# A change to a kernel

A Trainium2 kernel in Tile for eight cores. Each change is traced through the code before it is run; then its result is given, and at the end why.

## The inputs

From the reference program:

~~~python
D_MODEL = 1024
BATCH = 1
SEQ = 128
DEPTH = 2
DEC_BATCH = 1
DEC_SEQ = 256
PAST_LEN = 128
GRID_W = 64
N_MIXERS = 2
N_HYENA_LAYERS = (DEPTH + 1) // 2
N_ATTN_LAYERS = DEPTH // 2
SHORT_CONV = 3
FILTER_HIDDEN = 64
N_BANDS = 16
POS_EMB_DIM = 1 + 2 * N_BANDS
DECAY_TARGET = 1e-2
FAST_DECAY_PCT = 0.3
SLOW_DECAY_PCT = 1.5
N_HEADS = 16
HEAD_DIM = D_MODEL // N_HEADS
WIN_ROWS = 8
WIN_COLS = 16
Q_BLOCK = 128
N_GROUPS = 4
EXPERTS_PER_GROUP = 4
N_EXPERTS = N_GROUPS * EXPERTS_PER_GROUP
TOP_K = 2
D_EXPERT = 512
DEEPNORM_ALPHA = (2 * DEPTH) ** 0.25
DEEPNORM_BETA = (8 * DEPTH) ** -0.25
LN_EPS = 1e-5
kernel_name = 'hybrid_hyena_natten_hmoe_diffusion_step'
~~~

The reference program's inputs, by name, type and shape, before any split over the cores:

~~~text
x_prompt: bfloat16 [1, 128, 1024]
x_sample: bfloat16 [1, 256, 1024]
cache_k: bfloat16 [1, 1, 16, 128, 64]
cache_v: bfloat16 [1, 1, 16, 128, 64]
c: bfloat16 [1, 1024]
c_ctx: bfloat16 [1024]
w_ada: bfloat16 [2, 1024, 6144]
b_ada: bfloat16 [2, 6144]
ln_g: bfloat16 [2, 2, 1024]
ln_b: bfloat16 [2, 2, 1024]
hy_w_in: bfloat16 [1, 1024, 3072]
hy_b_in: bfloat16 [1, 3072]
hy_conv_w: bfloat16 [1, 3, 3072]
hy_conv_b: bfloat16 [1, 3072]
hy_f_w1: bfloat16 [1, 33, 64]
hy_f_b1: bfloat16 [1, 64]
hy_f_w2: bfloat16 [1, 64, 64]
hy_f_b2: bfloat16 [1, 64]
hy_f_w3: bfloat16 [1, 64, 2048]
hy_f_freq: bfloat16 [1, 64]
hy_decay: bfloat16 [1, 2048]
hy_d: bfloat16 [1, 1024]
hy_w_out: bfloat16 [1, 1024, 1024]
hy_b_out: bfloat16 [1, 1024]
na_w_qkv: bfloat16 [1, 1024, 3072]
na_b_qkv: bfloat16 [1, 3072]
na_rpb: bfloat16 [1, 16, 15, 31]
na_w_out: bfloat16 [1, 1024, 1024]
na_b_out: bfloat16 [1, 1024]
moe_w_group: bfloat16 [2, 1024, 4]
moe_b_group: bfloat16 [2, 4]
moe_w_expert: bfloat16 [2, 1024, 16]
moe_b_expert: bfloat16 [2, 16]
moe_w_up: bfloat16 [2, 16, 1024, 1024]
moe_w_down: bfloat16 [2, 16, 512, 1024]
~~~

## The kernel

This version passes the check below. Parts that the changes do not touch are left out, as marked.

~~~python
import math
import numpy as np
import ml_dtypes
import concourse.bass as bass
from concourse import mybir
BF = mybir.dt.bfloat16
F32 = mybir.dt.float32
I32 = mybir.dt.int32
ALU = mybir.AluOpType
ACTF = mybir.ActivationFunctionType
AX = mybir.AxisListType
E8 = ("core_a", "core_b", "hbm")
# ... lines 13 to 30 left out
def _consts():
    cS, sS = _dft(256)
    cP, sP = _dft(128)
# ... lines 34 to 43 left out
    ident = np.eye(128)
    q = np.arange(128)[:, None] % 64
    k = np.arange(256)[None, :] % 64
    st = np.clip(q - 8, 0, 48)
# ... lines 48 to 64 left out
def kernel(tc, ins, outs):
    nc = tc.nc
    ins = {k: v[:] for k, v in ins.items()}
    V, A, P, T, S = nc.vector, nc.scalar, nc.gpsimd, nc.tensor, nc.sync
# ... lines 69 to 72 left out
    with (
        tc.sbuf_pool(name="wts", bufs=1) as W,
        tc.sbuf_pool(name="act", bufs=1) as B,
# ... lines 76 to 83 stand in the diff
        pidP = P.partition_id()
        def own(n):
            return bass.ds(pid * n, n)
# ... lines 87 to 90 left out
        def exchange(out, in_, stream=None, **kw):
            with tc.collective(replica_groups=G8, shared_outs=[out], sems=1, stream=stream) as cc:
                (r,) = cc.sems
                inc = cc.remote_dma_broadcast_einops(out, in_, remote_sem=r, **kw)
                cc.wait_inc(r, inc, acquire=[out])
        def ps(shape, dt=F32, pool=None, nm="ps"):
            pool = pool or PC
            return pool.tile(shape, dt, name=nm, tag="x")
        ident_t = W.tile([128, 128], BF, name="ident")
        ident = ident_t[:]
        prA = B.tile([18, 128], BF, name="prA")
        prF = B.tile([4, 128], BF, name="prF")
# ... lines 103 to 105 left out
        wadaB = [W.tile([128, 8, 512], BF, name=f"wadaB{l}", tag="wadaB") for l in range(2)]
        wsrc = [ins["w_ada"][l].rearrange("(t p) n -> p t n", p=128) for l in range(2)]
        featT = B.tile([33, 384], F32, name="featT", tag="mr")
        fw1 = B.tile([33, 64], BF, name="fw1")
        fw2 = B.tile([64, 64], BF, name="fw2")
        fw3 = B.tile([64, 2, 128], BF, name="fw3")
# ... lines 112 to 118 stand in the diff
        ones = B.tile([128, 128], BF, name="ones")
        onesm = B.tile([128, 128], BF, name="onesm")
        S.dma_start(out=prA[0:8], in_=ins["c"][0].rearrange("(t p) -> t p", p=128))
# ... lines 122 to 127 stand in the diff
            out=decb[:],
            in_=ins["hy_decay"][0].rearrange("(a n) -> a n", a=2)[:, ownA(128)][None].to_broadcast([128, 2, 128]),
# ... lines 130 to 145 stand in the diff
            chain.append(i)
# ... lines 147 to 153 stand in the diff
        R_BIN, R_CW, R_CB = 0, 3, 12
        P.dma_start(out=csm[:], in_=cs_d[:])
        P.dma_start(out=prZ[0:3], in_=ins["hy_b_in"][0].rearrange("(a n) -> a n", a=3)[:, ownP(128)])
        P.dma_start(out=prZ[3:12], in_=ins["hy_conv_w"][0].rearrange("j (a n) -> (j a) n", a=3)[:, ownP(128)])
        P.dma_start(out=prZ[12:15], in_=ins["hy_conv_b"][0].rearrange("(a n) -> a n", a=3)[:, ownP(128)])
        P.dma_start(out=fw2[:], in_=ins["hy_f_w2"][0])
        P.dma_start(out=fw3[:], in_=ins["hy_f_w3"][0].rearrange("k (a n) -> k a n", a=2)[:, :, ownP(128)])
        P.dma_start(out=drow[:], in_=ins["hy_d"][:, ownP(128)])
        R_LNG, R_LNB, R_HBO, R_NBO, R_QKV, R_AB0, R_AB1 = 0, 32, 64, 72, 80, 83, 87
        win = W.tile([128, 8, 3, 128], BF, name="win", tag="win")
# ... lines 164 to 173 left out
        S.dma_start(out=prB[0:32], in_=ins["ln_g"].rearrange("l s (t p) -> (l s t) p", p=128))
        S.dma_start(out=prB[32:64], in_=ins["ln_b"].rearrange("l s (t p) -> (l s t) p", p=128))
        S.dma_start(out=prB[64:72], in_=ins["hy_b_out"][0].rearrange("(t p) -> t p", p=128))
        S.dma_start(out=prB[72:80], in_=ins["na_b_out"][0].rearrange("(t p) -> t p", p=128))
        S.dma_start(out=prB[80:83], in_=ins["na_b_qkv"][0].rearrange("(a n) -> a n", a=3)[:, own(128)])
        S.dma_start(out=prB[83:87], in_=ins["b_ada"][0, 2048:6144][own(512)].rearrange("(j p) -> j p", p=128))
        S.dma_start(out=prB[87:89], in_=ins["b_ada"][1, 0:2048][own(256)].rearrange("(j p) -> j p", p=128))
        S.dma_start(out=prB[89:93], in_=ins["b_ada"][1, 2048:6144][own(512)].rearrange("(j p) -> j p", p=128))
        big(wadaB[0], wsrc[0][:, :, 2048:6144][:, :, own(512)], 2)
        dft = W.tile([128, 2560], BF, name="dft", tag="dft")
        load(dft[:], dft_d[:])
        F_S = dft[:, 0:1024].rearrange("p (i t k) -> p i t k", i=2, t=2)
# ... lines 186 to 194 stand in the diff
                ins["na_rpb"][0, :, 4:11][bass.ds(pid * 2 + h, 1)].rearrange("h a b -> (h a) b"),
            )
        wr = [B.tile([128, 8, 20], BF, name=f"wr{l}") for l in range(2)]
        br = [B.tile([1, 20], BF, name=f"br{l}") for l in range(2)]
        def load_router(l):
            small(wr[l][:, :, 0:4], ins["moe_w_group"][l].rearrange("(t p) n -> p t n", p=128))
# ... lines 201 to 206 left out
        wup = [W.tile([128, 2, 8, 1024], BF, name=f"wup{l}", tag=f"wup{l}") for l in range(2)]
        wdn = [W.tile([128, 2, 4, 1024], BF, name=f"wdn{l}", tag="wdn") for l in range(2)]
        def load_up(l, e):
            big(wup[l][:, e], ins["moe_w_up"][l, e].rearrange("(t p) n -> p t n", p=128), 8)
        def load_dn(l):
# ... lines 212 to 219 stand in the diff
        big(wadaB[1], wsrc[1][:, :, 2048:6144][:, :, own(512)], 4)
        wqkv = W.tile([128, 8, 3, 128], BF, name="wqkv", tag="win")
        for a in (1, 0, 2):
            load(
                wqkv[:, :, a],
                ins["na_w_qkv"][0].rearrange("(t p) (a n) -> p t a n", p=128, a=3)[:, :, a, own(128)],
            )
        kc = B.tile([128, 2, 64], BF, name="kc")
        small(kc[:], ins["cache_k"][0, 0][own(2)].rearrange("h t d -> t h d"))
        vc = B.tile([128, 2, 64], BF, name="vc")
        small(vc[:], ins["cache_v"][0, 0][own(2)].rearrange("h t d -> t h d"))
# ... lines 231 to 236 stand in the diff
                src = bass.AP(tensor=rpd, offset=(h * 7 - r + 3) * 8128 + 63, ap=[[126, 64], [8128, 4], [1, 64]])
                small(
                    bias[64 * (r % 2) : 64 * (r % 2) + 64, h, r // 2].rearrange("p (a b) -> p a b", a=4), src
                )
        big(wout[1], ins["na_w_out"][0].rearrange("(t p) n -> p t n", p=128), 8)
        load_up(1, 0)
        load_up(1, 1)
        load_dn(1)
# ... lines 245 to 257 stand in the diff
        pfc = B.tile([64, 4], F32, name="pfc")
        pzc = B.tile([128, 15], F32, name="pzc")
        pcb = B.tile([128, 96], F32, name="pcb")
# ... lines 261 to 269 stand in the diff
        def ada(l, parts):
            J = sum((2, 4)[q] for q in parts)
            pm = ps([128, J, 2], nm="pm")
            j0 = 0
            for q in parts:
# ... lines 275 to 294 left out
        def lncol(base, l, s_):
            o = base + (l * 2 + s_) * 8
            return pcb[:, o : o + 8]
# ... lines 298 to 309 left out
        def alpha_cols(name, l, s_):
            a = B.tile([128, 2, 8], F32, name=f"al{name}")
            P.tensor_scalar_mul(a[:, 0], lncol(R_LNG, l, s_), ALPHA)
            P.tensor_scalar_mul(a[:, 1], lncol(R_LNB, l, s_), ALPHA)
            return a[:, 0], a[:, 1]
        def mod(l, c):
            return mods[l][:, :, c]
        def bc(col, n):
# ... lines 318 to 332 stand in the diff
                        T.transpose(px[:, k, 128 * t : 128 * t + 128], x3[:, tt, c : c + 128], ident)
                s.px.append(px)
        fsc = B.tile([64, 1], F32, name="fsc")
        def sin_layer(pre, brow_, out, i):
            arg = B.tile([64, 384], F32, name=f"arg{i}", tag="yrP")
            V.tensor_scalar(arg[:], pre, pfc[:, brow_ : brow_ + 1], fsc[:], ALU.add, ALU.mult)
# ... lines 339 to 342 left out
        def filter_taps(t):
            p3 = ps([128, 256], nm="p3")
            T.matmul(p3[:], h2[:, 128 * t : 128 * t + 128], fw3[:].rearrange("k a n -> k (a n)"), start=True, stop=True)
            hh = Q.tile([128, 256], F32, name="hh")
            V.tensor_tensor(hh[:], p3[:], dec[t][:], ALU.mult)
            if t != 1:
                V.tensor_tensor(hh[0:1, 0:128], hh[0:1, 0:128], drow[:], ALU.add)
            V.tensor_tensor(hs[:, t], hh[:, 0:128], hh[:, 128:256], ALU.add)
            V.tensor_tensor(hd[:, t], hh[:, 128:256], hh[:, 0:128], ALU.subtract)
        def filter_spectrum(f):
            pk = ps([128, 2, 128], nm="pk")
            for i, src in enumerate((hs, hd)):
                if f < 2:
                    for t in range(2):
                        T.matmul(pk[:, i], F_S[:, i, t, 128 * f : 128 * f + 128], src[:, t], start=(t == 0), stop=(t == 1))
                else:
                    T.matmul(pk[:, i], F_P[:, i], src[:, 2], start=True, stop=True)
            sc = 1.0 / 256 if f < 2 else 1.0 / 128
            A.mul(out=K1[:, f], in_=pk[:], mul=sc)
            A.mul(out=K2[:, f, 0], in_=pk[:, 1], mul=-sc)
            A.mul(out=K2[:, f, 1], in_=pk[:, 0], mul=sc)
        cf, ag = [None, None], [None, None]
        cq, lc = [None, None], []
# ... lines 366 to 369 left out
        kcT = B.tile([128, 128], BF, name="kcT")
        def prologue():
            ppA = ps([128, 18], BF, nm="ppA")
            T.transpose(ppA[:], prA[:], ident[0:18, 0:18])
            V.tensor_copy(pa_[:], ppA[:])
            sct = B.tile([128, 16], F32, name="sct")
            A.activation(out=sct[:], in_=pa_[:, 0:16], func=ACTF.Tanh, scale=0.5)
# ... lines 377 to 398 stand in the diff
                dec[t] = d
            A.preload_act_table_set("silu_and_others")
            for a in (2, 1, 0):
                for j in range(3):
                    i = 3 * j + a
                    P.tensor_scalar_mul(dg[:, i], ident, pzc[:, R_CW + i : R_CW + i + 1])
# ... lines 405 to 423 stand in the diff
            cf[0] = ln_mod("f0", lncol(R_LNG, 0, 0), lncol(R_LNB, 0, 0), mod(0, 4), mod(0, 3))
            ag[0] = alpha_cols("f0", 0, 0)
# ... lines 426 to 524 stand in the diff
            vb = t([128, 8, 2 * n], BF, "vb")
            v1 = t([128, 8, n], BF, "v1")
# ... lines 527 to 533 stand in the diff
            mean = t([128, n], BF, "mean")
            msq, var = t([128, n], F32, "msq"), t([128, n], F32, "var")
            y, w, rstd = t([128, n], F32, "y0"), t([128, n], F32, "w0"), t([128, n], BF, "rstd")
            A.copy(out=mean[:], in_=pst[:, 0:n])
            A.activation(out=msq[:], in_=pst[:, 0:n], func=ACTF.Square)
# ... lines 539 to 550 stand in the diff
            V.tensor_tensor(h[:], gv[:], bn(rstd), ALU.mult)
            V.tensor_tensor(h[:], h[:], bc(b, n), ALU.add)
            s.h, s.v1, s.rstd, s.nn = h, v1, rstd, nn
            s.bn = bn
        def residual(s, g, b):
            n = s.n
            P.tensor_tensor(s.nn[:], s.v1[:], s.bn(s.rstd), ALU.mult)
            Rr = B.tile([128, 8, n], BF, name="Rr", tag=f"Rr{s.nm}")
            tmp = B.tile([128, 8, n], BF, name="Rt", tag=f"Rt{s.nm}")
            P.tensor_tensor(tmp[:], s.nn[:], bc(g, n), ALU.mult)
            P.tensor_tensor(Rr[:], tmp[:], bc(b, n), ALU.add)
            s.Rr = Rr
        def gather(s):
            n = s.n
# ... lines 565 to 586 stand in the diff
            L = ps([n, 20], nm="L")
            for k in range(8):
                T.matmul(L[:], h[:, k], wr[l][:, k], start=(k == 0), stop=False)
            T.matmul(L[:], ones[0:1, 0:n], br[l][:], start=False, stop=True)
# ... lines 591 to 619 left out
        def comb_rows(s):
            n = s.n
            cd = B.tile([n, 2, 8, n], BF, name="cd", tag=f"cd{s.nm}")
            for e in range(2):
                P.tensor_tensor(cd[:, e], ident[0:n, None, 0:n].to_broadcast([n, 8, n]), s.cw[:, :, e : e + 1].to_broadcast([n, 8, n]), ALU.mult)
            pcbb = ps([128, 2, s.N], nm="pcbb")
            for e in range(2):
                T.matmul(pcbb[:, e], ones[0:n, :], cd[:, e].rearrange("p r i -> p (r i)"), start=True, stop=True)
            s.cb = B.tile([128, 2, s.N], BF, name="cb", tag=f"cb{s.nm}")
# ... lines 629 to 635 stand in the diff
            def scale(e, j0):
                for j in range(j0, j0 + J):
                    V.tensor_tensor(hid[:, e, j], hid[:, e, j], s.cb[:, e], ALU.mult)
            def gate(e, j0, pab):
                th = Q.tile([128, J, N], F32, name="th", tag="th")
                A.activation(out=th[:], in_=pab[:, 0], func=ACTF.Tanh, scale=0.5)
# ... lines 642 to 651 left out
            for e in range(2):
                for j0 in range(0, 4, J):
# ... lines 654 to 664 left out
                    if c_ == 3:
                        comb_rows(s)
                        have = True
                        for a in late:
                            scale(*a)
                        yield 0.4, 0.0, True
# ... lines 671 to 680 stand in the diff
                o = ysa[:, q, :, f0 : f0 + G].rearrange("p r f i -> p f r i")
                src = pd[:].rearrange("p f (r i) -> p f r i", r=8)
                if (f0 // G) % 2:
                    A.copy(out=o, in_=src)
                else:
                    V.tensor_copy(o, src)
# ... lines 687 to 689 left out
            for q in range(pieces):
                for f0 in range(0, F, G):
# ... lines 692 to 694 left out
                    for g in range(G):
                        c = 128 * (F * q + f0 + g)
                        for e in range(2):
                            for j in range(4):
                                T.matmul(pd[:, g], wdn[l][:, e, j, c : c + 128], hid[:, e, j], start=(e + j == 0), stop=(e == 1 and j == 3))
                    if prev:
# ... lines 701 to 721 stand in the diff
                b = pcb[:, R_QKV + a : R_QKV + a + 1]
                qk[a] = B.tile([128, N], BF, name="qk", tag=f"qk{s.nm}{a}")
                if a == 0:
# ... lines 725 to 757 stand in the diff
                    T.matmul(pt[:, c], pr[:, 128 * c : 128 * c + 128], dgn[:], start=True, stop=True)
                pts = Q.tile([128, nk, 128], BF, name=f"pts{w}")
                if h:
# ... lines 761 to 794 stand in the diff
            kvv = kvA[:].rearrange("p r (a h d) -> p r a h d", a=2, h=2)
# ... lines 796 to 806 stand in the diff
                for k in range(4):
                    T.transpose(pf[:, 128 * k : 128 * k + 128], s.h[:, 4 * half + k], ident)
                if half:
# ... lines 810 to 821 stand in the diff
        def layer1_cols2():
            late[1](V)
            lc.extend(
                [
                    ln_mod("f1", lncol(R_LNG, 1, 0), lncol(R_LNB, 1, 0), mod(1, 4), mod(1, 3)),
                    ln_mod("q", lncol(R_LNG, 0, 1), lncol(R_LNB, 0, 1), mod(1, 1), mod(1, 0)),
                ]
            )
            P.tensor_tensor(bgq_t[:], mod(1, 2), c2(pcb[:, R_NBO : R_NBO + 8]), ALU.mult)
# ... lines 831 to 843 stand in the diff
            st = [[0.0, False, g] for g in gens]
            while st:
                ready = [x for x in st if x[0] <= now + 1e-9]
                if not ready:
                    now = min(x[0] for x in st)
                    continue
                ready.sort(key=lambda x: x[1])
                x = ready[0]
                try:
                    pe, lat, bulk = next(x[2])
                except StopIteration:
                    st.remove(x)
                    continue
                now += pe
                x[0], x[1] = now + lat, bulk
# ... lines 859 to 862 stand in the diff
~~~

## The check

Each version is built for the chip and then run in the instruction-level simulator with its race detector on. The run must end, and the outputs must be finite and agree with the reference within bounds. A version can fail by a data race, a semaphore race, a deadlock, NaN or inf, wrong values, a read of memory that it has not written, or a refusal by the build. The simulator fills memory that was never written with NaN and refuses most reads of bytes that still belong to an earlier tile. Tile gives a tile its slot at its first write; tiles of one tag take their slots in the order in which the code first writes them, while other ready work may be reordered; a deadlock over slots is found when the kernel is built.

## Change 1, to the kernel above

~~~diff
--- before.py
+++ after.py
@@ -76,8 +76,7 @@
         tc.sbuf_pool(name="rot", bufs=2) as Q,
         tc.psum_pool(name="psM", bufs=3) as PM,
         tc.psum_pool(name="psC", bufs=3) as PC,
-        tc.psum_pool(name="psS", bufs=1) as PFS,
-        tc.psum_pool(name="psP", bufs=1) as PFP,
+        tc.psum_pool(name="psF", bufs=2) as PF,
     ):
         pid = S.partition_id()
         pidA = A.partition_id()
@@ -112,7 +111,7 @@
         csm = B.tile([128, 4], F32, name="csm")
         drow = B.tile([1, 128], BF, name="drow")
         decb = B.tile([128, 2, 128], BF, name="decb")
-        x3 = B.tile([128, 3, 1024], BF, name="x3", tag="yrS")
+        x3 = W.tile([128, 3, 1024], BF, name="x3", tag="wup1")
         prZ = B.tile([15, 128], BF, name="prZ")
         prB = B.tile([128, 128], BF, name="prB")
         rp = B.tile([14, 128], BF, name="rp")
@@ -122,6 +121,9 @@
         A.dma_start(out=ident_t[:], in_=id_d[:])
         S.dma_start(out=prA[8:16], in_=ins["c_ctx"].rearrange("(t p) -> t p", p=128))
         A.dma_start(out=prA[16:18], in_=ins["b_ada"][0][ownA(256)].rearrange("(j p) -> j p", p=128))
+        P.dma_start(out=prF[0:1, 0:64], in_=ins["hy_f_b1"])
+        P.dma_start(out=prF[1:2, 0:64], in_=ins["hy_f_b2"])
+        P.dma_start(out=prF[2:3, 0:64], in_=ins["hy_f_freq"])
         for h in range(2):
             S.dma_start(out=wadaA[0][:, 4 * h : 4 * h + 4], in_=wsrc[0][:, 4 * h : 4 * h + 4, own(256)])
         A.dma_start(
@@ -130,16 +132,13 @@
         )
         A.preload_act_table_set("exp_and_others")
         S.dma_start(out=featT[:], in_=feat_d[:])
-        A.dma_start(out=prF[0:1, 0:64], in_=ins["hy_f_b1"])
         S.dma_start(out=fw1[:], in_=ins["hy_f_w1"][0])
-        A.dma_start(out=prF[1:2, 0:64], in_=ins["hy_f_b2"])
-        A.dma_start(out=prF[2:3, 0:64], in_=ins["hy_f_freq"])
         V.memset(prB[:], 0.0)
         V.memset(rp[:], 0.0)
         V.memset(ones[:], 1.0)
         V.memset(onesm[:], 1.0 / 1024)
         chain = []
-        def load(out, in_, depth=3):
+        def load(out, in_, depth=4):
             i = S.dma_start(out=out, in_=in_)
             if len(chain) >= depth:
                 tc.add_manual_dep(i.ins, chain[-depth].ins.name, SYNC, reason="pace")
@@ -147,7 +146,7 @@
             return i
         def small(out, in_):
             return S.dma_start(out=out, in_=in_)
-        def big(out, in_, parts, depth=3):
+        def big(out, in_, parts, depth=4):
             n = out.shape[1] // parts
             for i in range(parts):
                 load(out[:, n * i : n * i + n], in_[:, n * i : n * i + n], depth=depth)
@@ -186,9 +185,10 @@
         I_S = dft[:, 1024:2048].rearrange("p (i t k) -> p i t k", i=2, t=2)
         F_P = dft[:, 2048:2304].rearrange("p (i k) -> p i k", i=2)
         I_P = dft[:, 2304:2560].rearrange("p (i k) -> p i k", i=2)
-        xo = [B.tile([32, 1024], BF, name="xoS", tag="yfS"), B.tile([16, 1024], BF, name="xoP", tag="yfP")]
-        small(xo[0][:], ins["x_sample"][0][own(32)])
-        small(xo[1][:], ins["x_prompt"][0][own(16)])
+        xo = {c: B.tile([16, 1024], BF, name=f"xo{c}", tag=f"yf{c}") for c in "PAB"}
+        small(xo["P"][:], ins["x_prompt"][0][own(16)])
+        small(xo["A"][:], ins["x_sample"][0, 0:128][own(16)])
+        small(xo["B"][:], ins["x_sample"][0, 128:256][own(16)])
         for h in range(2):
             small(
                 rp[7 * h : 7 * h + 7, 48:79],
@@ -212,8 +212,6 @@
             for e in range(2):
                 big(wdn[l][:, e], ins["moe_w_down"][l, e].rearrange("(t p) n -> p t n", p=128), 4)
         load_up(0, 0)
-        rpd = nc.dram_tensor("rpd", [14, 64 * 127], BF)
-        load(rpd[:].rearrange("a (c n) -> a c n", n=127), rp[:, None, 0:127].to_broadcast([14, 64, 127]))
         load_up(0, 1)
         load_dn(0)
         big(wadaA[1], wsrc[1][:, :, own(256)], 2)
@@ -231,6 +229,8 @@
         maskt = B.tile([128, 256], BF, name="maskt")
         small(maskt[:], mask_d[:])
         load_router(1)
+        rpd = nc.dram_tensor("rpd", [14, 64 * 127], BF)
+        load(rpd[:].rearrange("a (c n) -> a c n", n=127), rp[:, None, 0:127].to_broadcast([14, 64, 127]))
         bias = B.tile([128, 2, 2, 256], BF, name="bias")
         for h in range(2):
             for r in range(4):
@@ -245,13 +245,14 @@
         ST = []
         class Stream:
             pass
-        for i, (nm, n, x_t) in enumerate((("S", 32, (0, 1)), ("P", 16, (2,)))):
+        for nm in "PAB":
             s = Stream()
-            s.i, s.nm, s.n, s.N, s.xt = i, nm, n, 8 * n, x_t
-            s.pf = (PFS, PFP)[i]
+            s.i, s.nm, s.n, s.N = int(nm == "P"), nm, 16, 128
             ST.append(s)
-        sS, sP = ST
-        order = (sP, sS)
+        sP, sA, sB = ST
+        hS, hP = Stream(), Stream()
+        hS.i, hS.nm, hS.N, hS.xt = 0, "S", 256, (0, 1)
+        hP.i, hP.nm, hP.N, hP.xt = 1, "P", 128, (2,)
         mods = [B.tile([128, 2, 6, 8], F32, name=f"mods{l}") for l in range(2)]
         scond = B.tile([128, 2, 8], BF, name="scond")
         pa_ = B.tile([128, 18], F32, name="pa_")
@@ -261,9 +262,9 @@
         sc0 = B.tile([128, 2, 8], F32, name="sc0")
         dg = B.tile([128, 9, 128], BF, name="dg")
         zp = {}
-        for s in order:
+        for s in (hP, hS):
             for a in range(3):
-                z = B.tile([128, s.N + 2], BF, name=f"zp{s.nm}{a}", tag=f"qk{s.nm}{a}")
+                z = B.tile([128, s.N + 2], BF, name=f"zp{s.nm}{a}")
                 V.memset(z[:, 0:1], 0.0)
                 V.memset(z[:, s.N + 1 : s.N + 2], 0.0)
                 zp[s.nm, a] = z
@@ -318,15 +319,15 @@
             return col[:, :, None].to_broadcast([128, 8, n])
         hs = B.tile([128, 3, 128], BF, name="hs")
         hd = B.tile([128, 3, 128], BF, name="hd")
-        K1 = B.tile([128, 3, 2, 128], BF, name="K1")
-        K2 = B.tile([128, 3, 2, 128], BF, name="K2")
+        K1 = B.tile([128, 3, 2, 128], BF, name="K1", tag="ysA")
+        K2 = B.tile([128, 3, 2, 128], BF, name="K2", tag="yrA")
         h1 = B.tile([64, 384], F32, name="h1")
         h2 = B.tile([64, 384], BF, name="h2")
         dec = {}
         def x_transposed(s):
             s.px = []
             for half in range(2):
-                px = ps([128, 4, s.N], BF, nm="px", pool=PM if s is sP else (PFS, PFP)[half])
+                px = ps([128, 4, s.N], BF, nm="px", pool=PM if s is hP else PF)
                 for k in range(4):
                     for t, tt in enumerate(s.xt):
                         c = 128 * (4 * half + k)
@@ -377,22 +378,22 @@
             V.tensor_scalar(sct[:], sct[:], 0.5, 0.5, ALU.mult, ALU.add)
             V.tensor_tensor(scond[:].rearrange("p c t -> p (c t)"), sct[:], pa_[:, 0:16], ALU.mult)
             spreadA = ada(0, (0,))
-            ppF = ps([64, 4], BF, nm="ppF")
-            T.transpose(ppF[:], prF[:, 0:64], ident[0:4, 0:4])
-            ppZ = ps([128, 16], BF, nm="ppZ")
-            T.transpose(ppZ[:, 0:15], prZ[:], ident[0:15, 0:15])
             fw1f = B.tile([33, 64], F32, name="fw1f")
             V.tensor_copy(fw1f[:], fw1[:])
             p1 = ps([64, 384], nm="p1")
             T.matmul(p1[:], fw1f[:], featT[:], start=True, stop=True)
+            ppF = ps([64, 4], BF, nm="ppF")
+            T.transpose(ppF[:], prF[:, 0:64], ident[0:4, 0:4])
             V.tensor_copy(pfc[:], ppF[:])
             V.tensor_scalar_mul(fsc[:], pfc[:, 2:3], 1.0 / TWO_PI)
+            ppZ = ps([128, 16], BF, nm="ppZ")
+            T.transpose(ppZ[:, 0:15], prZ[:], ident[0:15, 0:15])
             V.tensor_copy(pzc[:], ppZ[:, 0:15])
             dabs = B.tile([128, 256], F32, name="dabs")
             dfl = decb[:].rearrange("p a n -> p (a n)")
             V.scalar_tensor_tensor(dabs[:], dfl, -1.0, dfl, ALU.mult, ALU.max)
             for t in (2, 0, 1):
-                d = B.tile([128, 256], F32, name=f"dec{t}", tag="vbS" if t == 0 else f"dec{t}")
+                d = B.tile([128, 256], F32, name=f"dec{t}")
                 A.activation(out=d[:], in_=dabs[:], func=ACTF.Exp, scale=csm[:, t : t + 1])
                 if t != 1:
                     P.tensor_scalar_mul(d[:, 128:256], d[:, 128:256], csm[:, 3:4])
@@ -405,19 +406,20 @@
             sin_layer(p1[:], 0, h1[:], 0)
             fw2f = B.tile([64, 64], F32, name="fw2f")
             V.tensor_copy(fw2f[:], fw2[:])
-            x_transposed(sP)
+            x_transposed(hP)
             p2 = ps([64, 384], nm="p2")
             T.matmul(p2[:], fw2f[:], h1[:], start=True, stop=True)
-            x_transposed(sS)
+            x_transposed(hS)
             spreadA(V)
             V.tensor_scalar_add(sc0[:], mod(0, 1), 1.0)
-            modulate_x(sP)
+            modulate_x(hP)
             sin_layer(p2[:], 1, h2[:], 1)
-            modulate_x(sS)
+            modulate_x(hS)
         def prologue2():
             ppB = ps([128, 128], BF, nm="ppB")
             T.transpose(ppB[:], prB[:], ident)
-            V.tensor_copy(pcb[:], ppB[:, 0:96])
+            V.tensor_scalar_mul(pcb[:, 0:32], ppB[:, 0:32], 0.375)
+            V.tensor_copy(pcb[:, 32:96], ppB[:, 32:96])
             late.append(ada(0, (1,)))
         def prologue3():
             late[0](V)
@@ -426,99 +428,118 @@
             ag[1] = alpha_cols("f1", 1, 0)
             aq[:] = alpha_cols("q", 0, 1)
         def modulate_x(s):
-            s.xm = B.tile([128, 8, s.N], BF, name=f"xm{s.nm}", tag=f"hid{s.nm}")
+            s.xm = [
+                B.tile([128, 4, s.N], BF, name=f"xm{s.nm}{h}", tag=f"hT{'AB'[h]}" if s is hS else f"xmP{h}") for h in range(2)
+            ]
             for k in range(4):
                 sc, sh = sc0[:, s.i, k : k + 1], mods[0][:, s.i, 0, k : k + 1]
-                V.tensor_scalar(s.xm[:, k], s.px[0][:, k], sc, sh, ALU.mult, ALU.add)
+                V.tensor_scalar(s.xm[0][:, k], s.px[0][:, k], sc, sh, ALU.mult, ALU.add)
                 sc, sh = sc0[:, s.i, 4 + k : 5 + k], mods[0][:, s.i, 0, 4 + k : 5 + k]
-                A.activation(out=s.xm[:, 4 + k], in_=s.px[1][:, k], func=ACTF.Identity, scale=sc, bias=sh)
+                A.activation(out=s.xm[1][:, k], in_=s.px[1][:, k], func=ACTF.Identity, scale=sc, bias=sh)
         def first_residual(s):
             n = s.n
-            xoT = B.tile([128, 8, n], F32, name=f"xoT{s.nm}", tag="dec1" if s is sS else "dec2")
+            xoT = B.tile([128, 8, n], F32, name=f"xoT{s.nm}", tag=f"xoT{s.nm}")
             pxo = ps([128, 8, n], BF, nm="pxo")
             for k in range(8):
-                T.transpose(pxo[:, k], xo[s.i][:, 128 * k : 128 * k + 128], ident[0:n, 0:n])
+                T.transpose(pxo[:, k], xo[s.nm][:, 128 * k : 128 * k + 128], ident[0:n, 0:n])
             A.mul(out=xoT[:], in_=pxo[:], mul=ALPHA)
             gb = B.tile([128, 8], F32, name=f"gb{s.nm}")
             P.tensor_tensor(gb[:], mods[0][:, s.i, 2], pcb[:, R_HBO : R_HBO + 8], ALU.mult)
             s.Rr = B.tile([128, 8, n], BF, name=f"Rr0{s.nm}", tag=f"Rr{s.nm}")
             P.tensor_tensor(s.Rr[:], xoT[:], bc(gb[:], n), ALU.add)
-        def hyena(s):
-            N, i = s.N, s.i
-            nt = N // 128
-            fs = (0, 1) if s is sS else (2,)
-            def zmm(a):
-                pz = ps([128, N], pool=PM, nm="pz")
+        def hyena():
+            def zmm(s, a):
+                pz = ps([128, s.N], pool=PM, nm="pz")
                 for k in range(8):
-                    T.matmul(pz[:], win[:, k, a], s.xm[:, k], start=(k == 0), stop=(k == 7))
+                    T.matmul(pz[:], win[:, k, a], s.xm[k // 4][:, k % 4], start=(k == 0), stop=(k == 7))
                 bcol = pzc[:, R_BIN + a : R_BIN + a + 1]
-                if s is sP:
-                    V.tensor_scalar(zp[s.nm, a][:, 1 : N + 1], pz[:], bcol, None, ALU.add)
+                z = zp[s.nm, a][:, 1 : s.N + 1]
+                if s is hP:
+                    V.tensor_scalar(z, pz[:], bcol, None, ALU.add)
                 else:
-                    A.activation(out=zp[s.nm, a][:, 1 : N + 1], in_=pz[:], func=ACTF.Identity, bias=bcol)
-            def conv(a):
-                pcv = ps([128, N], pool=PM, nm="pcv")
+                    A.activation(out=z, in_=pz[:], func=ACTF.Identity, bias=bcol)
+            def conv(s, a):
+                pcv = ps([128, s.N], pool=PM, nm="pcv")
                 for j in range(3):
-                    T.matmul(pcv[:], dg[:, 3 * j + a], zp[s.nm, a][:, j : j + N], start=(j == 0), stop=(j == 2))
+                    T.matmul(pcv[:], dg[:, 3 * j + a], zp[s.nm, a][:, j : j + s.N], start=(j == 0), stop=(j == 2))
                 return pcv, pzc[:, R_CB + a : R_CB + a + 1]
-            zmm(2)
-            yield (1.7 if s is sS else 1.4), 0.0, False
-            zmm(1)
-            pcv, cb = conv(2)
-            vs = B.tile([128, N], F32, name=f"vs{s.nm}", tag=f"cb{s.nm}")
-            A.activation(out=vs[:], in_=pcv[:], func=ACTF.Identity, bias=cb)
-            if s is sP:
-                filter_taps(2)
-            yield (1.4 if s is sS else 0.8), 0.0, False
-            zmm(0)
-            pcv, cb = conv(1)
-            u = B.tile([128, N], BF, name=f"u{s.nm}")
-            V.scalar_tensor_tensor(u[:], pcv[:], cb, vs[:], ALU.add, ALU.mult)
-            if s is sP:
-                filter_spectrum(2)
-                filter_taps(0)
-                filter_taps(1)
-                prologue2()
-            yield (1.4 if s is sS else 1.4), 0.4, False
-            pu = ps([128, nt, 128], BF, nm="pu")
-            for t in range(nt):
-                T.transpose(pu[:, t], u[:, 128 * t : 128 * t + 128], ident)
-            ut = B.tile([128, nt, 128], BF, name=f"ut{s.nm}")
-            V.tensor_copy(ut[:], pu[:])
-            pcv, cb = conv(0)
-            x0s = B.tile([128, N], F32, name=f"x0{s.nm}", tag=f"cd{s.nm}")
-            A.activation(out=x0s[:], in_=pcv[:], func=ACTF.Identity, bias=cb)
-            yield 0.5, 0.2, False
-            AB = B.tile([128, len(fs), 2, 2, 128], BF, name=f"AB{s.nm}")
-            for fi, f in enumerate(fs):
-                pU = ps([128, 2, 128], nm="pU")
-                for i_ in range(2):
-                    for t in range(nt):
-                        Fm = F_S[:, i_, t, 128 * f : 128 * f + 128] if s is sS else F_P[:, i_]
-                        T.matmul(pU[:, i_], Fm, ut[:, t], start=(t == 0), stop=(t == nt - 1))
-                V.tensor_tensor(AB[:, fi, 0], pU[:], K1[:, f], ALU.mult)
-                V.tensor_tensor(AB[:, fi, 1], pU[:], K2[:, f], ALU.mult)
-            if s is sP:
-                filter_spectrum(0)
-                filter_spectrum(1)
-            else:
-                A.preload_act_table_set("exp_and_others")
-            yield 0.4, 0.7, False
-            py = ps([128, N], pool=s.pf, nm="py")
-            cnt, tot = 0, 4 * len(fs)
-            for fi in range(len(fs)):
-                for i_ in range(2):
-                    for h in range(2):
-                        Im = I_S[:, i_, fi] if s is sS else I_P[:, i_]
-                        T.matmul(py[:], AB[:, fi, i_, h], Im, start=(cnt == 0), stop=(cnt == tot - 1))
-                        cnt += 1
-            yx = B.tile([128, 8, s.n], BF, name=f"yx{s.nm}")
-            V.tensor_tensor(yx[:].rearrange("p r i -> p (r i)"), py[:], x0s[:], ALU.mult)
-            s.mix_in = yx
-            yield (1.0 if s is sS else 0.4), 0.3, False
+            def conv_v(s):
+                pcv, cb = conv(s, 2)
+                s.vs = B.tile([128, s.N], F32, name=f"vs{s.nm}", tag="ysB" if s is hS else "ysP")
+                A.activation(out=s.vs[:], in_=pcv[:], func=ACTF.Identity, bias=cb)
+            def conv_u(s):
+                pcv, cb = conv(s, 1)
+                s.u = B.tile([128, s.N], BF, name=f"u{s.nm}")
+                V.scalar_tensor_tensor(s.u[:], pcv[:], cb, s.vs[:], ALU.add, ALU.mult)
+            def turn(s):
+                nt = s.N // 128
+                pu = ps([128, nt, 128], BF, nm="pu")
+                for t in range(nt):
+                    T.transpose(pu[:, t], s.u[:, 128 * t : 128 * t + 128], ident)
+                s.ut = B.tile([128, nt, 128], BF, name=f"ut{s.nm}")
+                V.tensor_copy(s.ut[:], pu[:])
+            def conv_x0(s):
+                pcv, cb = conv(s, 0)
+                s.x0 = B.tile([128, s.N], F32, name=f"x0{s.nm}", tag="yrB" if s is hS else "x0P")
+                A.activation(out=s.x0[:], in_=pcv[:], func=ACTF.Identity, bias=cb)
+            def spectrum(s):
+                nt = s.N // 128
+                fs = (0, 1) if s is hS else (2,)
+                s.AB = B.tile([128, len(fs), 2, 2, 128], BF, name=f"AB{s.nm}", tag="hidA" if s is hS else "hidB")
+                for fi, f in enumerate(fs):
+                    pU = ps([128, 2, 128], nm="pU")
+                    for i_ in range(2):
+                        for t in range(nt):
+                            Fm = F_S[:, i_, t, 128 * f : 128 * f + 128] if s is hS else F_P[:, i_]
+                            T.matmul(pU[:, i_], Fm, s.ut[:, t], start=(t == 0), stop=(t == nt - 1))
+                    V.tensor_tensor(s.AB[:, fi, 0], pU[:], K1[:, f], ALU.mult)
+                    V.tensor_tensor(s.AB[:, fi, 1], pU[:], K2[:, f], ALU.mult)
+            def back(s, dst):
+                nf = s.N // 128
+                py = ps([128, s.N], pool=PF, nm="py")
+                cnt, tot = 0, 4 * nf
+                for fi in range(nf):
+                    for i_ in range(2):
+                        for h in range(2):
+                            Im = I_S[:, i_, fi] if s is hS else I_P[:, i_]
+                            T.matmul(py[:], s.AB[:, fi, i_, h], Im, start=(cnt == 0), stop=(cnt == tot - 1))
+                            cnt += 1
+                for t, d in enumerate(dst):
+                    d.mix_in = B.tile([128, 8, 16], BF, name=f"yx{d.nm}")
+                    c = slice(128 * t, 128 * t + 128)
+                    V.tensor_tensor(d.mix_in[:].rearrange("p r i -> p (r i)"), py[:, c], s.x0[:, c], ALU.mult)
+                    send_mix(d)
+            zmm(hP, 2)
+            zmm(hP, 1)
+            filter_taps(2)
+            zmm(hP, 0)
+            conv_v(hP)
+            conv_u(hP)
+            zmm(hS, 2)
+            turn(hP)
+            conv_x0(hP)
+            filter_spectrum(2)
+            zmm(hS, 1)
+            spectrum(hP)
+            filter_taps(0)
+            filter_taps(1)
+            zmm(hS, 0)
+            conv_v(hS)
+            conv_u(hS)
+            back(hP, (sP,))
+            turn(hS)
+            filter_spectrum(0)
+            filter_spectrum(1)
+            conv_x0(hS)
+            A.preload_act_table_set("exp_and_others")
+            spectrum(hS)
+            prologue2()
+            back(hS, (sA, sB))
+            prologue3()
+            for s in ST:
+                first_residual(s)
         def layer_norm(s, po, gcol, Rr, g, b, pe):
             n = s.n
-            big_ = s is sS
             bn = lambda ap: ap[:, None, :].to_broadcast([128, 8, n])
             def t(shape, dt, nm):
                 return B.tile(shape, dt, name=nm, tag=f"{nm}{s.nm}")
@@ -527,7 +548,7 @@
             V.tensor_tensor(v1[:], po[:], bc(gcol, n), ALU.mult)
             V.tensor_tensor(vb[:, :, 0:n], v1[:], Rr[:], ALU.add)
             V.tensor_tensor(vb[:, :, n : 2 * n], vb[:, :, 0:n], vb[:, :, 0:n], ALU.mult)
-            yield pe, (1.3 if big_ else 1.0), False
+            yield pe, 1.0, False
             pst = ps([128, 2 * n], nm="pst")
             for k in range(8):
                 T.matmul(pst[:], onesm[:], vb[:, k], start=(k == 0), stop=(k == 7))
@@ -539,12 +560,11 @@
             V.tensor_tensor(v1[:], vb[:, :, 0:n], bn(mean), ALU.subtract)
             V.scalar_tensor_tensor(var[:], pst[:, n : 2 * n], EPS, msq[:], ALU.add, ALU.subtract)
             V.tensor_scalar_max(var[:], var[:], EPS)
-            V.tensor_scalar(y[:].bitcast(I32), var[:].bitcast(I32), 1, None, ALU.arith_shift_right)
-            V.tensor_scalar(y[:].bitcast(I32), y[:].bitcast(I32), -1.0, float(0x5F3759DF), ALU.mult, ALU.add)
-            for it in range(2):
-                V.tensor_tensor(w[:], y[:], y[:], ALU.mult)
-                V.scalar_tensor_tensor(w[:], w[:], -0.5, var[:], ALU.mult, ALU.mult)
-                V.scalar_tensor_tensor(rstd[:] if it else y[:], w[:], 1.5, y[:], ALU.add, ALU.mult)
+            V.tensor_scalar(y[:].bitcast(I32), var[:].bitcast(I32), -0.5, float(0x5F3759DF), ALU.mult, ALU.add)
+            V.tensor_tensor(w[:], y[:], y[:], ALU.mult)
+            V.tensor_tensor(w[:], w[:], var[:], ALU.mult)
+            V.scalar_tensor_tensor(w[:], w[:], -10.0 / 3.0, w[:], ALU.add, ALU.mult)
+            V.scalar_tensor_tensor(rstd[:], w[:], 5.0, y[:], ALU.add, ALU.mult)
             gv, h = t([128, 8, n], BF, "gv"), t([128, 8, n], BF, "h")
             nn = t([128, 8, n], BF, "nn")
             P.tensor_tensor(gv[:], v1[:], bc(g, n), ALU.mult)
@@ -565,22 +585,19 @@
             hT = B.tile([128, 8, 8 * n], BF, name="hT", tag=f"hT{s.nm}")
             exchange(hT[:], s.h[:].rearrange("p k i -> p (k i)"), repeat="R p f -> S p R f", stream=("h", s.nm))
             s.hT = hT[:].rearrange("p r (k i) -> p r k i", k=8)
+        def send_mix(s):
+            yT = B.tile([128, 8, s.n], BF, name=f"yT{s.nm}")
+            exchange(yT[:], s.mix_in[:], rearrange="R p S f -> S p R f", stream=("y", s.nm))
+            s.yT = yT
         def mixer_out(s, l):
-            n, i = s.n, s.i
-            yT = B.tile([128, 8, n], BF, name=f"yT{l}{s.nm}")
-            exchange(yT[:], s.mix_in[:], rearrange="R p S f -> S p R f", stream=("y", s.nm))
-            if l == 0:
-                if s is sP:
-                    prologue3()
-                first_residual(s)
-            yield (0.4 if l == 0 else 0.0), 1.5, False
-            po = ps([128, 8, n], pool=s.pf, nm="po")
+            n, i, yT = s.n, s.i, s.yT
+            po = ps([128, 8, n], pool=PF, nm="po")
             for m in range(8):
                 for k in range(8):
                     T.matmul(po[:, m], wout[l][:, k, 128 * m : 128 * m + 128], yT[:, k], start=(k == 0), stop=(k == 7))
-            yield from layer_norm(s, po, mods[l][:, i, 2], s.Rr, cf[l][0][:, i], cf[l][1][:, i], 1.7)
+            yield from layer_norm(s, po, mods[l][:, i, 2], s.Rr, cf[l][0][:, i], cf[l][1][:, i], 1.8)
             gather(s)
-            yield 0.3, (2.6 if s is sS else 2.2), False
+            yield 0.3, 2.2, False
             yield from router(s, l)
         def router(s, l):
             n, h = s.n, s.h
@@ -629,7 +646,7 @@
             A.copy(out=s.cb[:], in_=pcbb[:])
         def moe(s, l, hook=None):
             N, n = s.N, s.n
-            J = 1 if s is sS else 2
+            J = 2
             hid = B.tile([128, 2, 4, N], BF, name="hid", tag=f"hid{s.nm}")
             fl = lambda ap: ap.rearrange("p j n -> p (j n)")
             late = []
@@ -671,10 +688,10 @@
                     if hook and c_ in hook:
                         yield hook[c_](), 0.0, True
             gate(*prev)
-            pieces = 2 if s is sS else 1
+            pieces = 1
             F = 8 // pieces
             G = 512 // N
-            fT = ps([128, 8, n], pool=s.pf, nm="fT")
+            fT = ps([128, 8, n], pool=PF, nm="fT")
             ysa = B.tile([128, pieces, 8, F, n], BF, name="ys", tag=f"ys{s.nm}")
             yra = B.tile([128, pieces, 8, F * n], BF, name="yr", tag=f"yr{s.nm}")
             def evict(q, f0, pd):
@@ -701,21 +718,22 @@
                         evict(*prev)
                     prev = (q, f0, pd)
             evict(*prev)
-            yield 2.15, 2.6, True
+            yield 2.15, 2.4, True
             for q in range(pieces):
                 for r in range(8):
                     T.matmul(fT[:, F * q : F * q + F].rearrange("p a b -> p (a b)"), ident, yra[:, q, r], start=(r == 0), stop=(r == 7))
             s.fT = fT
+        sA.k = sB.k = None
         def attention(s):
             N, n, i = s.N, s.n, s.i
             while cq[0] is None:
                 yield 0.0, 0.5, False
-            yield from layer_norm(s, s.fT, mods[0][:, i, 5], s.Rr, cq[0][:, i], cq[1][:, i], 1.0 if s is sS else 0.5)
+            yield from layer_norm(s, s.fT, mods[0][:, i, 5], s.Rr, cq[0][:, i], cq[1][:, i], 0.5)
             gather(s)
             residual(s, aq[0], bgq[:, i])
-            yield 0.3, (4.8 if s is sS else 3.8), False
+            yield 0.3, 3.4, False
             qk = [None] * 3
-            for a in (1, 0, 2):
+            for a in (1, 2, 0):
                 pq = ps([128, N], nm="pq")
                 for k in range(8):
                     T.matmul(pq[:], wqkv[:, k, a], s.hT[:, :, k], start=(k == 0), stop=(k == 7))
@@ -725,33 +743,44 @@
                     V.tensor_scalar(qk[a][:], pq[:], b, 0.125, ALU.add, ALU.mult)
                 else:
                     A.activation(out=qk[a][:], in_=pq[:], func=ACTF.Identity, bias=b)
-            yield (3.3 if s is sS else 1.8), 0.3, False
-            units = [(h, q) for q in range(N // 128) for h in range(2)]
-            w = 384 if s is sS else 128
+            srcs = [qk[2]] if s is not sP else [qk[2], qk[1]]
+            vv = B.tile([128, len(srcs), 128], BF, name=f"vv{s.nm}")
+            pv = ps([128, len(srcs), 128], BF, nm="pv")
+            for t, src in enumerate(srcs):
+                T.transpose(pv[:, t], src[:], ident)
+            A.copy(out=vv[:], in_=pv[:])
+            s.vv, s.k = vv, qk[1]
+            yield 1.9, 0.3, False
+            if s is not sP:
+                while sA.k is None or sB.k is None:
+                    yield 0.0, 0.3, False
+            w = 128 if s is sP else 384
             nk = w // 128
-            po = ps([128, N], pool=s.pf, nm="pao")
-            U = [dict() for _ in units]
-            def score(u):
-                h, q = units[u]
-                hs_, qs = slice(64 * h, 64 * h + 64), slice(128 * q, 128 * q + 128)
+            q = int(s is sB)
+            keys = [qk[1]] if s is sP else [sA.k, sB.k]
+            U = [dict(), dict()]
+            for h in range(2):
+                hs_ = slice(64 * h, 64 * h + 64)
                 sp = ps([128, w], nm="sp")
-                if s is sS:
-                    T.matmul(sp[:, 0:256], qk[0][hs_, qs], qk[1][hs_, 0:256], start=True, stop=False)
-                    T.matmul(sp[:, 0:256], ident, bias[:, h, q], start=False, stop=False)
-                    T.matmul(sp[:, 0:256], ident, maskt[:], start=False, stop=True)
-                    T.matmul(sp[:, 256:384], qk[0][hs_, qs], kcT[hs_, :], start=True, stop=True)
-                else:
-                    T.matmul(sp[:], qk[0][hs_, qs], qk[1][hs_, :], start=True, stop=True)
-                st = B.tile([128, 4], F32, name="ast", tag=f"ast{s.nm}{u}")
+                for c in range(nk):
+                    o = sp[:, 128 * c : 128 * c + 128]
+                    if s is sP:
+                        T.matmul(o, qk[0][hs_, :], keys[0][hs_, :], start=True, stop=True)
+                    elif c < 2:
+                        T.matmul(o, qk[0][hs_, :], keys[c][hs_, :], start=True, stop=False)
+                        T.matmul(o, ident, bias[:, h, q, 128 * c : 128 * c + 128], start=False, stop=True)
+                    else:
+                        T.matmul(o, qk[0][hs_, :], kcT[hs_, :], start=True, stop=True)
+                st = B.tile([128, 4], F32, name="ast", tag=f"ast{s.nm}{h}")
                 V.tensor_reduce(st[:, 1:2], sp[:], op=ALU.max, axis=AX.X, negate=True)
                 pr = Q.tile([128, w], BF, name=f"apr{w}")
                 A.activation(out=pr[:], in_=sp[:], func=ACTF.Exp, bias=st[:, 1:2], accum_out=st[:, 2:3])
-                U[u].update(st=st, pr=pr)
-            def probs(u):
-                h, q = units[u]
-                st, pr = U[u]["st"], U[u]["pr"]
+                U[h].update(st=st, pr=pr)
+            yield 0.8, 1.0, False
+            for h in range(2):
+                st, pr = U[h]["st"], U[h]["pr"]
                 V.reciprocal(st[:, 3:4], st[:, 2:3])
-                dgn = Q.tile([128, 128], BF, name=f"dgn{s.nm}")
+                dgn = Q.tile([128, 128], BF, name="dgn")
                 V.tensor_scalar_mul(dgn[:], ident, st[:, 3:4])
                 pt = ps([128, nk, 128], nm="pt")
                 for c in range(nk):
@@ -761,34 +790,19 @@
                     V.tensor_copy(pts[:], pt[:])
                 else:
                     A.copy(out=pts[:], in_=pt[:])
-                U[u]["pts"] = pts
-            def mix(u):
-                h, q = units[u]
-                hs_, qs = slice(64 * h, 64 * h + 64), slice(128 * q, 128 * q + 128)
+                U[h]["pts"] = pts
+            yield 0.8, 0.7, False
+            po = ps([128, N], pool=PF, nm="pao")
+            for h in range(2):
+                hs_ = slice(64 * h, 64 * h + 64)
                 for c in range(nk):
-                    vt = vv[:, c, hs_] if (c < 2 and s is sS) else (vc[:, h] if s is sS else vv[:, 0, hs_])
-                    T.matmul(po[hs_, qs], vt, U[u]["pts"][:, c], start=(c == 0), stop=(c == nk - 1))
-            score(0)
-            score(1)
-            srcs = [qk[2][:, 0:128], qk[2][:, 128:256]] if s is sS else [qk[2][:], qk[1][:]]
-            vv = B.tile([128, 2, 128], BF, name=f"vv{s.nm}")
-            pv = ps([128, 2, 128], BF, nm="pv")
-            for t in range(2):
-                T.transpose(pv[:, t], srcs[t], ident)
-            A.copy(out=vv[:], in_=pv[:])
-            s.vv = vv
-            yield 1.0, 1.2, False
-            nu = len(units)
-            for u in range(nu):
-                probs(u)
-                if u + 2 < nu:
-                    score(u + 2)
-                yield 0.6, 0.6, False
-                mix(u)
+                    vt = vv[:, 0, hs_] if s is sP else ((sA.vv, sB.vv)[c][:, 0, hs_] if c < 2 else vc[:, h])
+                    T.matmul(po[hs_, :], vt, U[h]["pts"][:, c], start=(c == 0), stop=(c == nk - 1))
             ao = B.tile([128, 8, n], BF, name=f"ao{s.nm}")
             V.tensor_copy(ao[:].rearrange("p r i -> p (r i)"), po[:])
             s.mix_in = ao
-            yield 0.2, 0.6, False
+            send_mix(s)
+            yield 0.4, 1.8, False
         def kv_out():
             kvA = W.tile([128, 8, 256], BF, name="kvA", tag="dft")
             exchange(kvA[:], sP.vv[:].rearrange("p a n -> p (a n)"), repeat="R p f -> S p R f", stream="m")
@@ -796,11 +810,11 @@
             for i in range(2):
                 for hh in range(2):
                     S.dma_start(out=outs[3 - i][0, 0].rearrange("(r h) t d -> t r h d", h=2)[:, :, hh], in_=kvv[:, :, i, hh])
-        yg = W.tile([32, 2, 8, 1024], BF, name="yg", tag="wup0")
+        yg = W.tile([16, 2, 8, 1024], BF, name="yg", tag="wup0")
         def final(s):
             n = s.n
-            yield from layer_norm(s, s.fT, mods[1][:, s.i, 5], s.Rr, lncol(R_LNG, 1, 1), lncol(R_LNB, 1, 1), 1.0 if s is sS else 0.5)
-            yield 0.3, (2.8 if s is sS else 2.2), False
+            yield from layer_norm(s, s.fT, mods[1][:, s.i, 5], s.Rr, lncol(R_LNG, 1, 1), lncol(R_LNB, 1, 1), 0.5)
+            yield 0.3, 2.0, False
             yf = B.tile([n, 1024], BF, name=f"yf{s.nm}", tag=f"yf{s.nm}")
             for half in range(2):
                 pf = ps([n, 512], BF, nm="pf")
@@ -810,12 +824,14 @@
                     V.tensor_copy(yf[:, 512:1024], pf[:])
                 else:
                     A.copy(out=yf[:, 0:512], in_=pf[:])
-            yga = yg[0:n, s.i]
+            yga = yg[:, int(s is sA)]
             exchange(yga, yf[:], repeat="R p f -> S p R f", stream=("c", s.nm))
-            S.dma_start(out=outs[1 - s.i][0].rearrange("(r i) d -> i r d", r=8), in_=yga)
+            o = {"P": outs[0][0], "A": outs[1][0, 0:128], "B": outs[1][0, 128:256]}[s.nm]
+            S.dma_start(out=o.rearrange("(r i) d -> i r d", r=8), in_=yga)
             yield 1.0, 0.0, False
         def layer1_cols():
             late.append(ada(1, (0, 1)))
+            P.tensor_tensor(bias[:], bias[:], maskt[:, None, None, :].to_broadcast([128, 2, 2, 256]), ALU.add)
             pkc = ps([128, 128], BF, nm="pkc")
             T.transpose(pkc[:], kc[:].rearrange("p h d -> p (h d)"), ident)
             A.copy(out=kcT[:], in_=pkc[:])
@@ -831,13 +847,12 @@
             P.tensor_tensor(bgq_t[:], bgq_t[:], c2(aq[1]), ALU.add)
             cf[1], cq[:] = lc[0], lc[1]
         def stream(s):
-            first = s is sP
-            yield from hyena(s)
             yield from mixer_out(s, 0)
-            yield from moe(s, 0, None if first else {1: lambda: layer1_cols() or 1.4, 4: lambda: layer1_cols2() or 0.0})
+            hook = {2: lambda: layer1_cols() or 1.4, 4: lambda: layer1_cols2() or 0.0} if s is sA else None
+            yield from moe(s, 0, hook)
             yield from attention(s)
             yield from mixer_out(s, 1)
-            yield from moe(s, 1, {2: lambda: kv_out() or 0.0} if first else None)
+            yield from moe(s, 1, {2: lambda: kv_out() or 0.0} if s is sP else None)
             yield from final(s)
         def weave(gens):
             now = 0.0
@@ -859,4 +874,5 @@
         ET = mybir.EngineType
         with tc.manual_schedule(engines={ET.PE, ET.DVE, ET.Activation}):
             prologue()
-            weave([stream(sP), stream(sS)])
+            hyena()
+            weave([stream(s) for s in ST])
~~~

### Trace

1. The diff, in order.
- Pools: psS and psP (1 buffer each) become psF with 2; banks 3+3+2 = 8 as before.
- x3 moves to W under tag wup1. The prF loads move to the gpsimd queue. Load depth goes from 3 to 4.
- xo becomes three [16,1024] tiles under yfP, yfA, yfB. The rpd write moves to just before the bias loads.
- Streams become P, A, B of 128 tokens, with helpers hP and hS for the Hyena part. zp gets its own names.
- K1, K2 take tags ysA, yrA; xm of hS takes hTA, hTB; vs takes ysB, ysP; x0 takes yrB, x0P; AB takes hidA, hidB.
- The prologue is reordered. pcb[:,0:32] is scaled by 0.375 and the reciprocal root is shortened.
- hyena becomes straight-line. The y exchange moves into send_mix, and yT has one name for both layers.
- Attention takes keys from A and B together, and the mask is folded into bias. apr, pts and dgn rotate over 2 slots.
- yg shrinks to [16,2,8,1024], with P and B in one half. Hooks move to {2, 4} on A.

2. x3 and wup1. The load of wup[1] comes after x3 in the code and needs x3 released. x3's readers are the transposes in `x_transposed`, which need only x3, the identity and PM/PF slots. None of those waits on wup1, so the S queue stalls only for a while. This closes.

3. Prologue PC slots (3). ppA takes one and frees it at `V.tensor_copy(pa_...)`. The `ada` tile pm is read on VectorE inside `ada`, before p1 is written. p1 is held until sin_layer 0, and ppF takes another slot. `V.tensor_copy(pfc[:], ppF[:])` precedes the ppZ copy on VectorE. p2 comes after sin_layer 0 has read p1. No reversed order appears.

4. PF slots. The hS px tiles occupy both, one bank each ([128,4,256] bf16 = 2048 B). modulate_x reads one from VectorE and one from ScalarE, in different banks. py of hP then waits for that read. `po` in mixer_out is written and then read by `V.tensor_tensor(v1...)` with no yield between. pao is likewise copied at once.
Can fT be held? Yes, where `while cq[0] is None` yields. At most P and B can wait there; A sets cq from its own hook before it writes fT. Afterwards the LayerNorm read of P's fT needs only mods, so two slots suffice.

5. Borrowed tags. hTA and hTB (2048 B each for [128,4,256] and [128,8,128]) are last read in `zmm(hS, 0)`, before any gather. K1 and K2 are last read in `spectrum(hS)`, before ys/yr of A. AB of hP is read in `back(hP)` before hidB. vs and x0 end before ysB and yrB. Each later tile follows the earlier tile's last reader in code, so no cycle.

6. The reciprocal root. With w = y·y·var, the new lines give (w·w − 10w/3 + 5)·y. At w = 1 that is 8/3·y. The third-order formula is y(15 − 10w + 3w²)/8 = 3/8 of the same polynomial. Is 3/8 restored everywhere? `V.tensor_scalar_mul(pcb[:, 0:32], ppB[:, 0:32], 0.375)` covers all 32 gain columns (R_LNG = 0 up to R_LNB = 32). The printed gains for h, residual and final come through lncol(R_LNG...); nn is multiplied by such a gain in residual. Biases stay unscaled. The seed −0.5·bits + 0x5F3759DF works on fp32-converted integers; rounding of some tens of ulp is harmless, and the third-order error is about 1e-4. Values hold.

7. Token order. Stream A holds tokens 0..127 as 16r + i, B holds 128..255. `back` cuts py at 128t, keys are [sA.k, sB.k], bias uses q = int(s is sB), and outputs go to rows 0:128 and 128:256. P's vv is (v, k), as kv_out's `outs[3 - i]` needs. Score groups in one bank are opened and closed in turn, so a later start does not disturb an open sum; the Trainium skill's PSUM page warns of two groups open at once.

8. Bias and mask. `P.tensor_tensor(bias[:], bias[:], maskt...)` is SBUF only, legal on gpsimd, and comes before A's or B's attention because both wait for cq. The rpd write now directly precedes its reads. The old position had paced loads in between; the new one depends on Tile's dependence on the DRAM tensor. The write and reads name that same tensor, and Tile generates the waits from access history.

9. Output half 0 of yg: P, then B. The second exchange names it in `shared_outs=[out]`, and the first output DMA reads `yga`, so the second exchange opens behind that reader. The single yT name is similarly read in mixer_out 0 before send_mix of layer 1.

10. Is hook 4 reached with J = 2? There are 2·2 = 4 chunks, and the lines that step c_ are left out. If c_ counts 1..4, both hooks run; if it counts 0..3, cq stays None and weave never ends. The old `c_ == 3` test with P's J = 2 fits both. This stays open.

11. apr384 has two slots, now shared by A and B. A's scores fill both; B's scores may follow before A's second part. B's exp 0 then waits on ScalarE for A's pt 0 matmuls. PC holds B's sp 0 and sp 1, leaving one slot for A's pt 0. That matmul frees an apr slot, exp 0 frees sp 0, pt 1 takes it, and exp 1 runs. Then `A.copy(out=pts...)` proceeds, so the chain unwinds.
A P step between B's scores and A's pt that holds a PC tile drained by ScalarE (pst or pcbb) would close a cycle. weave's times put at most a step or so there, and expert chunks are the likely ones; their pool lines are left out.

12. Other waits in the weave: A and B each set `s.k` before waiting for the other, so neither generator spins for ever. dgn has no yield between writing and reading. pts of B can wait for A's mix, which needs no PC slot.

13. The riskiest new access is B's `apr384` write over A's; the freed sp slot closes it on the plain order. No printed line gives a certain fault. The remaining risk is a weave that never ends, from step 10, or a build-time deadlock, from step 11. The forecast is a pass with a sizeable deadlock share.

Verdict before the run: it passes the check (chance of passing: 60 in 100).

### Result

The version deadlocked.

~~~text
concourse.bass_interp.DeadlockException: Deadlock detected!
Tile apr384_2641 (needed by I-2642, InstActivation from kernel.py::777) is waiting for a slot of tag 'apr384' (without tag= or offset=, a tile's tag is its name) of pool 'rot' (bufs=2); all of that tag's slots are held by apr384_2621, apr384_2631.
If the tiles on a line above must be live at the same time, raise bufs= for their tag or give some of them another tag.
Core 0, ins I-2652, InstActivation from kernel.py::777 deadlocked waiting for instruction I-2642, InstActivation from kernel.py::777 to start in instruction I-2652
Core 0, ins I-2660, InstTensorCopy from kernel.py::646 deadlocked waiting for instruction I-2652, InstActivation from kernel.py::777 to start in instruction I-2660
Core 0, ins I-2661, InstTensorTensor from kernel.py::655 deadlocked waiting for instruction I-2660, InstTensorCopy from kernel.py::646 to complete in instruction I-2661
Core 0, ins I-2662, InstTensorTensor from kernel.py::655 deadlocked waiting for instruction I-2660, InstTensorCopy from kernel.py::646 to complete in instruction I-2662
Core 0, ins I-2662, InstTensorTensor from kernel.py::655 deadlocked waiting for instruction I-2661, InstTensorTensor from kernel.py::655 to start in instruction I-2662
Core 0, ins I-2663, InstTensorTensor from kernel.py::655 deadlocked waiting for instruction I-2662, InstTensorTensor from kernel.py::655 to start in instruction I-2663
Core 0, ins I-2665, InstReciprocal from kernels/tile_own_445121b0
~~~

## Trying a fix

Step 11 found it: I-2642 and I-2652 are B's exps, apr384_2621 and apr384_2631 A's tiles, I-2660 P's pcbb copy, I-2661 to I-2663 its scales; the I-2665 line is cut. Probabilities need storage per stream, as does `pts384`, held over a yield likewise.

~~~diff
--- before.py
+++ after.py
@@ -760,4 +760,5 @@
             keys = [qk[1]] if s is sP else [sA.k, sB.k]
             U = [dict(), dict()]
+            apr = B.tile([128, 2, w], BF, name="apr", tag=f"hid{s.nm}")
             for h in range(2):
                 hs_ = slice(64 * h, 64 * h + 64)
@@ -774,6 +775,6 @@
                 st = B.tile([128, 4], F32, name="ast", tag=f"ast{s.nm}{h}")
                 V.tensor_reduce(st[:, 1:2], sp[:], op=ALU.max, axis=AX.X, negate=True)
-                pr = Q.tile([128, w], BF, name=f"apr{w}")
-                A.activation(out=pr[:], in_=sp[:], func=ACTF.Exp, bias=st[:, 1:2], accum_out=st[:, 2:3])
+                pr = apr[:, h]
+                A.activation(out=pr, in_=sp[:], func=ACTF.Exp, bias=st[:, 1:2], accum_out=st[:, 2:3])
                 U[h].update(st=st, pr=pr)
             yield 0.8, 1.0, False
@@ -786,5 +787,5 @@
                 for c in range(nk):
                     T.matmul(pt[:, c], pr[:, 128 * c : 128 * c + 128], dgn[:], start=True, stop=True)
-                pts = Q.tile([128, nk, 128], BF, name=f"pts{w}")
+                pts = Q.tile([128, nk, 128], BF, name=f"pts{s.nm}")
                 if h:
                     V.tensor_copy(pts[:], pt[:])
~~~

Each stream's `hid` is idle during its own attention, and its 2048 bytes hold two heads of at most 768. B's exps then wait for nothing of A, and `ptsA` and `ptsB` remove the later twin. Space falls: 2048 bytes of `apr` slots go, 1536 bytes of `pts` slots come. The risk is a fault still hidden, such as PM slots over three expert streams in the second layer. Chance of passing: 77 in 100.

The patched version passed the check.

The run confirms that the cycle is gone and that no second fault shows in the check; the patched version was not run on a chip. It cures the fault and gives up no part of the change. The `ptsA`/`ptsB` split was not tested alone. "B's exps then wait for nothing of A" is too wide: the scores still read `sA.k`. "Step 11 found it" credits the right copy, but that step's link is a PC slot.

## Why change 1 failed

Two queues that keep code order close a cycle with no PC slot in it. ScalarE stops at the second stream's first exp. P's `A.copy(out=s.cb[:], in_=pcbb[:])` comes later on that queue, and the VectorE products of `scale` need `s.cb`.

- The slot that the exp wants is freed only when the first stream's `pt` matmuls have read `pr`. They also read `dgn`, which follows `V.reciprocal`. In code order that reciprocal stands behind P's products on VectorE, so it is likely the Reciprocal at which the listing ends.
- The copy is P's, since both other streams stand between their scores and their `pt` matmuls. That A came first, so that the stopped exps are B's as the text on the fix states outright, is likely; the listing names no stream.

Before the change only S used `apr384`, and `score(u + 2)` came after `probs(u)` in the same step. Each new probability tile thus followed, in code, the last reader of the tile it replaced. The rule is that on queues in code order a tile's first write may wait for its slot only if neither the instruction that frees it, nor anything that instruction waits for, is queued behind that write. Freeing the slot earlier in code than that write ensures this where the same holds for every other slot that the freeing instruction, its inputs and whatever is queued ahead of any of them wait for; a later release works only where none of its inputs or queues leads back to the write.

On a chip. The build stops while the instructions are being ordered, so no program exists and nothing reaches a chip.

The trace in hindsight. Step 11 came closest. It said "That matmul frees an apr slot" without tracing that matmul's other input: `dgn` needs `V.reciprocal`, queued on VectorE behind whatever stands between. It then warned of a step that "holds a PC tile drained by ScalarE" and named `pcbb`. The tile was the right one, but there is also a link without a PC slot: `scale` reads `s.cb`, which `A.copy` writes behind the blocked exp.

It played down the gap as "at most a step or so". One step suffices. A yields `0.8, 1.0`, and B's scores cost 0.8, so 0.2 remains in which a ready P step is placed first.

Step 12 closed `pts` with "needs no PC slot", the same incomplete test: B's copies into `pts384` wait for A's mix, which comes after a yield. No run showed a cycle there, and the patched version removes the sharing.

Step 10's open question is answered by the message: the stop lies past `while cq[0] is None`, so `layer1_cols2` had run. The patched version keeps that hook.

To carry over. When interleaved streams come to share a rotating tag and yield between filling its slots and releasing them, follow the releasing instruction back through all its inputs and engine queues, with another stream's step placed in the gap.
